# A change to a kernel

A Trainium2 kernel in raw Bass. Each change is traced through the code before it is run; then its result is given, and at the end why.

## The inputs

From the reference program:

~~~python
D_MODEL = 2048
BATCH = 1
SEQ = 256
DEPTH = 1
GRID_W = 64
CTX_LEN = 256
N_MOD = 6
RMS_EPS = 1e-6
RWKV_HEAD = 64
RWKV_DIM = D_MODEL
RWKV_HEADS = RWKV_DIM // RWKV_HEAD
N_DIR = 2
DECAY_LORA = 96
ICLR_LORA = 96
GATE_LORA = 256
LNX_EPS = 64e-5
GMLP_DIM = D_MODEL // 2
CHUNK = 128
GMLP_GROUPS = 8
GMLP_GROUP_CH = GMLP_DIM // GMLP_GROUPS
LN_EPS = 1e-5
D_FF = 5632
OFF_K = RWKV_DIM
OFF_V = 2 * RWKV_DIM
OFF_DEC = 3 * RWKV_DIM
OFF_ICLR = OFF_DEC + N_DIR * DECAY_LORA
OFF_GATE = OFF_ICLR + N_DIR * ICLR_LORA
RWKV_COLS = OFF_GATE + GATE_LORA
OFF_GATES = RWKV_COLS + 2 * GMLP_DIM
IN_COLS = OFF_GATES + 2 * D_MODEL
kernel_name = "hybrid_rwkv7_chunkmlp_convffn_dit_layer"
~~~

The reference program's inputs, by name, type and shape:

~~~text
x: float32 [1, 256, 2048]
c: float32 [1, 2048]
ctx: float32 [1, 256, 2048]
c_ctx: float32 [2048]
w_mod: float32 [1, 2048, 12288]
b_mod: float32 [1, 12288]
g_pre1: float32 [1, 2048]
g_post1: float32 [1, 2048]
g_pre2: float32 [1, 2048]
g_post2: float32 [1, 2048]
w_in: float32 [1, 2048, 12928]
conv_rwkv: float32 [1, 3, 6784]
w0: float32 [1, 2, 2048]
w_decay_up: float32 [1, 2, 96, 2048]
a0: float32 [1, 2, 2048]
w_iclr_up: float32 [1, 2, 96, 2048]
w_gate_up: float32 [1, 256, 2048]
k_k: float32 [1, 2048]
k_a: float32 [1, 2048]
r_k: float32 [1, 32, 64]
lnx_g: float32 [1, 2048]
lnx_b: float32 [1, 2048]
ln_v_g: float32 [1, 1024]
ln_v_b: float32 [1, 1024]
w_spatial: float32 [1, 8, 128, 128]
b_spatial: float32 [1, 8, 128]
w_proj_a: float32 [1, 2048, 2048]
w_proj_b: float32 [1, 1024, 2048]
w_out: float32 [1, 2048, 2048]
w_up: float32 [1, 2048, 11264]
conv_ffn: float32 [1, 3, 3, 11264]
w_down: float32 [1, 5632, 2048]
~~~

## The kernel

This version passes the check below. Parts that the changes do not touch are left out, as marked.

~~~python
from contextlib import ExitStack
import numpy as np
# ... lines 3 to 8 stand in the diff
D = 2048
KT = D // P
T = 256
TT = 512
HEAD = 64
C = 64
NCH = TT // C
PAIRS = D // P
LORA = 96
G = 1024
GG = G // P
FF = 5632
FT = FF // P
GRID = 64
ROWS = T // GRID
NMOD = 6 * KT
REG = KT * P
LEVELS = 6
# ... lines 27 to 36 left out
PK, PR, PV, PW0, PA0, PKK, PKA, PRK, PLG, PLB, PHW0, PHA0, PHKA, POKA = 0, 3, 6, 9, 11, 13, 14, 15, 16, 17, 18, 20, 22, 23
NPAR = 18
NPARX = 24
# ... lines 40 to 45 stand in the diff
        if name == phase:
            return total
        total = [a + b for a, b in zip(total, n)]
    raise ValueError(phase)
def layer_kernel(nc, io):
    ctx = ExitStack()
    with ctx:
        def sb(name, *shape):
            return ctx.enter_context(nc.sbuf_tensor(name, list(shape), F32))
        def bank(name):
# ... lines 56 to 64 stand in the diff
        score_mask = sb("score_mask", P, 2, P)
        off_mask = sb("off_mask", P, 2, LEVELS, C)
        eye2 = sb("eye2", P, C)
        scan_mask = sb("scan_mask", P, TT)
        modT = sb("modT", P, NMOD, 2)
# ... lines 70 to 84 left out
        rstd = sb("rstd", P, TT)
        gcol = sb("gcol", P, KT, 2)
        used = [0]
        def view(*shape):
            n = int(np.prod(shape))
            v = arena[:, used[0]:used[0] + n]
            used[0] += n
            assert used[0] <= ARENA, used
            if len(shape) == 1:
                return v
            names = "abcd"[:len(shape)]
            return v.rearrange("p (" + " ".join(names) + ") -> p " + " ".join(names),
                               **{k: s for k, s in zip(names, shape)})
# ... lines 98 to 123 left out
        yd = [view(T) for _ in range(2)]
        mod_sb = arena[:, used[0] - 2 * T:used[0]].rearrange("p (a b) -> p a b", b=P)
        rhs_sb = [view(C) for _ in range(2)]
        ST = [[view(HEAD) for _ in range(2)] for _ in range(2)]
# ... lines 128 to 136 stand in the diff
        bn = view(2, 2, 6)
        mv = view(2, 2)
        vrs = view(2)
# ... lines 140 to 162 stand in the diff
        loaded = [sem(f"region{r}_loaded") for r in range(4)]
        used = [sem(f"region{r}_used") for r in range(4)]
        consts_ld = sem("consts_loaded")
        x_ld = sem("x_loaded")
        seen = sem("waits_seen")
        act_step = sem("scalar_steps")
        dve_step = sem("vector_steps")
# ... lines 170 to 181 left out
        h_rdy = sem("h_latents_ready")
# ... lines 183 to 209 left out
        yr_ld = sem("rwkv_out_reloaded")
# ... lines 211 to 229 left out
        dev_rdy = sem("deviation_ready")
        dev2_rdy = sem("deviation_squares_ready")
# ... lines 232 to 237 stand in the diff
        vc_rdy = sem("gmlp_v_normed")
        gs_ps = sem("gmlp_spatial_done")
        gu_act = sem("gmlp_u_gelu_done")
        yg_rdy = sem("gmlp_out_ready")
        me_act = sem("merge_gates_ready")
        m_rdy = sem("merged_ready")
        o_sb = sem("w_out_copied")
        xr_ld = sem("x_reloaded")
        up_mid = sem("up_centre_tap_done")
        up_cv = sem("up_conv_done")
        up_act = sem("silu_done")
        ff_rdy = sem("ff_ready")
        dn_sb = sem("down_copied")
# ... lines 251 to 253 left out
        out_rdy = sem("output_ready")
        stored = sem("output_stored")
        def product_count(r, phase, k, i, per):
            return i * per + (loads_before(phase)[r] + k + 2)
        K_, R_, W0, A0, SSQ, W1, A1, V_ = range(8)
        SLOT = (K_, R_, V_)
        def item_count(i, n):
# ... lines 261 to 266 stand in the diff
            return v.rearrange("p (c t) -> p c t", t=C)
        class Steps:
            def __init__(self, eng, s):
                self.eng, self.sem, self.base, self.n, self.seen = eng, s, 0, 0, 0
                self.fixed = 0
            def tick(self, ins):
                ins.then_inc(self.sem, 1)
                self.n += 1
                return self.n
            def need(self, n):
                if n > self.seen:
                    self.eng.wait_ge(self.sem, self.base + n)
                    self.seen = n
            def enter(self, i, per):
                self.fixed += self.n
                self.base = i * per + self.fixed
                self.n = self.seen = 0
                self.per = per
            def straight(self):
                self.fixed += self.n
                self.base = self.fixed
                self.n = self.seen = 0
            def leave(self, passes):
                assert self.n == self.per, (self.n, self.per)
                self.fixed += self.per * passes
                self.base = self.fixed
                self.n = self.seen = 0
        def lora_tile(n):
            return lora_act[0:LORA, n] if n < 4 else gate_act[:, n - 4]
        four = [PB[0], PB[1], CH[0], CH[1]]
# ... lines 297 to 304 left out
        def _(sp):
# ... lines 306 to 331 left out
            def body(i, more):
                for k in range(4):
                    load(3, "pair", k, i, 4,
                         io["w_mod"][bass.ds(i * 4 + 32 + k, 1)].rearrange("a p n -> (a p) n"))
                    if k == 0 and more == 2:
                        load_head(0, i + 2)
                    if k == 0 and more >= 1:
                        sp.wait_ge(gb_ps, i + 1)
                        load_lora(i + 1)
                    if k == 0 and more == 2:
                        load_head(1, i + 2)
                if more == 2:
                    load_head(2, i + 2)
# ... lines 345 to 351 left out
            sp.wait_ge(pair_done, PAIRS + 1)
            sp.dma_start(vrow[:], io["lnv"].partition_broadcast(P)).then_inc(late_ld, 16)
            sp.dma_start(bsp[:], io["b_spatial"].partition_broadcast(P)).then_inc(late_ld, 16)
            sp.dma_start(wsp[:], io["w_spatial"]).then_inc(late_ld, 16)
            sp.dma_start(conv_all, io["conv_ffn"]).then_inc(cw_ld, 16)
            sp.wait_ge(yr_stored, 16 * PAIRS)
            sp.dma_start(yr, io["yr"]).then_inc(yr_ld, 16)
# ... lines 359 to 369 left out
            sp.wait_ge(m_rdy, KT + 1)
            sp.dma_start(xT[:], io["xT_all"][:, :, 0:T]).then_inc(xr_ld, 16)
            with sp.Fori(0, FT // 2) as i:
                for r in range(4):
                    load(r, "up", 0, i, 1, io["w_up"][bass.ds(i * 4 + r, 1)].rearrange("a p n -> (a p) n"))
            with sp.Fori(0, KT) as i:
                for r in range(4):
# ... lines 377 to 383 stand in the diff
            mm = nc.tensor.matmul
            def region(r, phase, k, i, per):
                pe.wait_ge(loaded[r], i * (16 * per) + 16 * (loads_before(phase)[r] + k + 1))
            def tile(r, kt, m=P):
                return ring[:, r, kt * m:(kt + 1) * m]
            def small():
                pe.sem_inc(seen, 1)
            for r in range(4):
                pe.sem_inc(used[r], 1)
            pe.sem_inc(proj_ps, 1)
            pe.sem_inc(pair_done, 1)
            pe.sem_inc(rs_rdy, 1)
            pe.sem_inc(kr_cp, 2)
            pe.sem_inc(yr_free, 1)
            def mod_tile(r, psum, n):
# ... lines 399 to 402 left out
                last.then_inc(used[r], 1)
# ... lines 404 to 415 left out
            pe.sem_inc(mod_cp, 1)
            pe.sem_inc(mod_rdy, 1)
            pe.sem_inc(mod_sum, 1)
# ... lines 419 to 473 left out
            def body(i, more):
# ... lines 475 to 487 left out
                for d in range(2):
# ... lines 489 to 508 left out
                    for ch in range(NCH):
                        for h in range(2):
                            rows, orow = slice(64 * h, 64 * h + 64), slice(64 - 64 * h, 128 - 64 * h)
# ... lines 512 to 555 left out
                for s in range(NCH):
                    if more >= 1 and 1 <= s <= 6:
                        project(i + 1, 2, s + 9, s + 10)
                    for d in range(2):
# ... lines 560 to 565 left out
                        for h in range(2):
                            rows, orow = slice(64 * h, 64 * h + 64), slice(64 - 64 * h, 128 - 64 * h)
# ... lines 568 to 612 left out
                mm(Q[0][:, 0:T], blk[:, :], ra, start=True, stop=True).then_inc(mean_ps, 1)
# ... lines 614 to 616 left out
                mm(Q[1][:, 0:T], blk[:, :], rb, start=True, stop=True).then_inc(var_ps, 1)
# ... lines 618 to 629 left out
            for h in range(2):
                for r in range(4):
                    region(r, "gv", h, 0, 0)
                    for k in range(4):
                        kt = 4 * r + k
                        for n in range(2):
# ... lines 636 to 650 stand in the diff
                        last = mm(CH[r % 2][:, n * P:(n + 1) * P], vcur[r % 2][:, n],
# ... lines 652 to 670 stand in the diff
            def add_square(src, first=False, last=False):
                m = mm(Q[0][:, 0:T], ones[:, :], src, start=first, stop=last)
                if last:
# ... lines 674 to 683 stand in the diff
                        add_square(sq[:, bass.ds(i * 4 + r - 1, 1), :].rearrange("p a b -> p (a b)"),
                                   first=first and r == 1)
            out_four(0, True)
            with pe.Fori(1, 4) as i:
                out_four(i, False)
            pe.wait_ge(o_sb, KT + 4)
            add_square(sq[:, KT - 1, :], last=True)
            for kt in range(KT):
                pe.wait_ge(sqt_rdy, kt + 1)
                add_square(sq[:, kt, :], first=kt == 0, last=kt == KT - 1)
            pe.sem_inc(up_cv, 2)
# ... lines 695 to 720 stand in the diff
                        add_square(sqd[1 - q], first=first)
            down_two(0, True)
            with pe.Fori(1, KT // 2) as i:
                down_two(i, False)
            pe.wait_ge(dn_sb, KT + 2)
            add_square(sqd[1], last=True)
        @block.scalar
        def _(act):
            A = Steps(act, act_step)
            f = nc.scalar.activation
            def product(r, phase, k, i, per):
                act.wait_ge(used[r], product_count(r, phase, k, i, per))
# ... lines 733 to 740 left out
            f(x_sq, hT[:], ACT.Square).then_inc(sq_rdy, 1)
            def mod_copy(i):
                product(3, "mod", 0, i, 1)
                act.wait_ge(mod_sum, i + 1)
                f(mod_sb, Q[0][:, :].rearrange("p (a b) -> p a b", b=P), ACT.Copy).then_inc(mod_cp, 1)
# ... lines 746 to 751 left out
            for kt in range(KT):
                f(hT[:, kt, T:TT], hT[:, kt, T:TT], ACT.Identity, scale=gcol[:, kt, 1:2],
                  bias=modT[:, kt, 1:2]).then_inc(hc_rdy, 1)
            for n in range(6):
                m = LORA if n < 4 else P
                product(n % 4, "lora", n // 4, 0, 0)
                f(lora_tile(n), PB[n % 2][0:m, :], ACT.Identity, scale=conv_lora[0:m, n, 1:2]).then_inc(lo_mid, 1)
# ... lines 759 to 797 left out
            def body(i, more):
                act.wait_ge(pair_done, i + 1)
                if more >= 1:
                    fetch(par_a, i + 1)
                act.wait_ge(vt_ps, i + 1)
                for h in range(2):
                    hr = slice(64 * h, 64 * h + 64)
                    last = f(VU[0][hr, :, h], chunks(CH[0][hr, :]), ACT.Copy)
                last.then_inc(vt_sb, 1)
                act.wait_ge(gb_ps, i + 1)
                act.wait_ge(bonv_rdy, i + 1)
                f(gT, CH[1][:, T:2 * T], ACT.Copy).then_inc(g_rdy, 1)
                for d in range(2):
                    for s in range(2):
                        act.wait_ge(xt_ps, i * 4 + 2 * d + s + 1)
                        f(XT[d][:, 4 * s:4 * s + 4], Q[2 * s + 1][:, :].rearrange("p (c n) -> p c n", c=4),
                          ACT.Copy).then_inc(xt_sb, 1)
                if more >= 1:
                    act.wait_ge(x_rdy, i * 2 + 2)
                    centre(i + 1, 1, par_a)
                    inputs(i + 1)
                product(3, "pair", 3, i, 4)
                f(mod_sb, CH[1][:, :].rearrange("p (a b) -> p a b", b=P), ACT.Copy).then_inc(mod_cp, 1)
                for s in range(NCH):
                    act.wait_ge(rhs_ps[1], i * NCH + s + 1)
                    f(rhs_sb[1], CH[1][:, 0:C], ACT.Copy).then_inc(rhs_cp[1], 1)
                    for d in range(2):
                        act.wait_ge(u_ps[d], i * NCH + s + 1)
                        f(VU[d][0:64, chunk_at(d, s), 1], CH[d][0:64, C:2 * C], ACT.Copy, scale=-1.0).then_inc(u_sb[d][1], 1)
                    if s >= 4:
                        for d in range(2):
                            ch = chunk_at(d, s)
                            act.wait_ge(y_ps[d], i * 4 + s - 3)
                            f(yd[d][:, ch * C:(ch + 1) * C], Q[2 * d][:, 0:C], ACT.Copy).then_inc(y_sb[d], 1)
                    if more >= 1 and s == NCH - 2:
                        centre(i + 1, 2, par_a)
                if more == 2:
                    act.wait_ge(x_rdy, i * 2 + 4)
                    fetch(par_ak, i + 2)
                    centre(i + 2, 0, par_ak)
                act.wait_ge(dev_rdy, i + 1)
                f(rb, ra, ACT.Square).then_inc(dev2_rdy, 1)
                act.wait_ge(var_ps, i + 1)
                A.need(A.tick(f(rb, Q[1][:, 0:T], ACT.Ln, scale=1.0 / HEAD, bias=scal[:, 2:3])))
                f(rb, rb, ACT.Exp, scale=-0.5).then_inc(rs_rdy, 1)
            with act.Fori(0, PAIRS - 2) as i:
                A.enter(i, 6)
                body(i, 2)
            A.leave(PAIRS - 2)
# ... lines 847 to 903 stand in the diff
            V = Steps(dve, dve_step)
            tt, ts, stt = nc.vector.tensor_tensor, nc.vector.tensor_scalar, nc.vector.scalar_tensor_tensor
            def product(r, phase, k, i, per):
                dve.wait_ge(used[r], product_count(r, phase, k, i, per))
            def flow(*ins):
                for x in ins:
                    V.need(V.tick(x))
# ... lines 911 to 914 left out
            ts(paramx[:, :, POKA:POKA + 1], params[:, :, PKA:PKA + 1], -0.5, 1.0, ALU.mult, ALU.add).then_inc(par_rdy, 1)
# ... lines 916 to 920 left out
            tt(csilp[:, :, 0:2], csil[:], cvec[:], ALU.mult).then_inc(csil_rdy, 1)
# ... lines 922 to 924 left out
            def mod_add(i):
                dve.wait_ge(mod_sum, i + 2)
                mod_out(Q[2][:, 0:8], i * 4).then_inc(mod_rdy, 1)
# ... lines 928 to 935 left out
            stt(gcol[:], modT[:, KT:2 * KT, :], 1.0, deep(gains[:, 0, :], 2), ALU.add, ALU.mult).then_inc(gcol_rdy, 1)
            dve.wait_ge(gcol_rdy, 1)
            for kt in range(KT):
                ts(hT[:, kt, 0:T], hT[:, kt, 0:T], gcol[:, kt, 0:1], modT[:, kt, 0:1], ALU.mult, ALU.add).then_inc(h_rdy, 1)
# ... lines 940 to 1008 left out
            def body(i, more):
# ... lines 1010 to 1084 left out
                tt(ra, yd[0], yd[1], ALU.add).then_inc(ysum_rdy, 1)
# ... lines 1086 to 1089 left out
                stt(ra, Q[0][:, 0:T], -1.0 / HEAD, ra, ALU.mult, ALU.add).then_inc(dev_rdy, 1)
# ... lines 1091 to 1097 left out
                tt(yr_out, ra, gT, ALU.mult).then_inc(pair_done, 1)
# ... lines 1099 to 1109 left out
            with dve.Fori(0, PAIRS - 2) as i:
                V.enter(i, BODY_STEPS)
                body(i, 2)
            V.leave(PAIRS - 2)
# ... lines 1114 to 1119 stand in the diff
                    m = V.tick(nc.vector.bn_stats(bn[:, n, h, :], vg[:, n, h * 512:(h + 1) * 512]))
            V.need(m)
            for n in range(2):
                nc.vector.bn_aggr(mv[:, n, :], bn[:, n].rearrange("p a b -> p (a b)")).then_inc(gv_st, 1)
            dve.wait_ge(gv_rs, 1)
# ... lines 1125 to 1156 stand in the diff
                m = [0] * KT
                for kt in range(KT + 1):
                    if kt < KT:
                        m[kt] = V.tick(stt(mixT[:, kt, :], mixT[:, kt, :], gcol[:, kt, 0:1], rstd[:, 0:T], ALU.mult, ALU.mult))
                    if kt:
                        V.need(m[kt - 1])
                        tt(out[:, kt - 1, :], xT[:, kt - 1, :], mixT[:, kt - 1, :], ALU.add).then_inc(done, 1)
            dve.wait_ge(xr_ld, 16)
# ... lines 1165 to 1206 stand in the diff
                pool.wait_ge(pair_done, i + 1)
                pool.wait_ge(x_rdy, i * 2 + 2)
                pool.sem_inc(seen, 1)
# ... lines 1210 to 1213 left out
                pool.sem_inc(seen, 1)
                nc.gpsimd.tensor_copy(VU[1][0:64, :, 0], VU[0][0:64, :, 0]).then_inc(vt_low, 1)
                nc.gpsimd.tensor_copy(VU[1][64:128, :, 1], VU[0][64:128, :, 1]).then_inc(vt_all, 1)
                pool.wait_ge(pair_done, i + 2)
                pool.sem_inc(seen, 1)
# ... lines 1219 to 1224 stand in the diff
def columns(v):
    v = v.reshape(v.shape[:-1] + (-1, P))
# ... lines 1227 to 1241 left out
def host_layout(a):
# ... lines 1243 to 1258 left out
    up = np.zeros((PAIRS, P, 6, P), w.dtype)
# ... lines 1260 to 1264 left out
    cv = a["conv_rwkv"][0]
# ... lines 1266 to 1293 left out
def kernel(**inputs):
# ... lines 1295 to 1298 left out
    io = {k: nc.dram_tensor(k + "_dram", v.shape, F32, kind="ExternalInput").ap() for k, v in arrays.items()}
    io["outT"] = nc.dram_tensor("out_dram", (P, KT, T), F32, kind="ExternalOutput").ap()
    io["yr"] = nc.dram_tensor("yr_scratch", (P, KT, T), F32).ap()
# ... lines 1302 to 1305 left out
~~~

## The check

Each version is built for the chip and then run in the instruction-level simulator with its race detector on. The run must end, and the outputs must be finite and agree with the reference within bounds. A version can fail by a data race, a semaphore race, a deadlock, NaN or inf, wrong values, a read of memory that it has not written, or a refusal by the build. The simulator fills memory that was never written with NaN and refuses most reads of bytes that still belong to an earlier tile. The race detector takes semaphore waits and drains, with what follows from them, as order. Queue order serves between TensorE's matmuls and transposes, except in the row-tile case below; on another engine it does not order a compute instruction's write after an earlier compute instruction's read, whatever the distance. It also counts as data races, when nothing orders them, two engines on one PSUM bank and 32-partition quadrant, reads included; two matmuls from different row tiles of one tiling mode into one bank and quadrant; and two Pool instructions in which different Q7 cores both read or both write the same 16 partitions, the cores being counted from each operand's start partition. A wait on an engine's compute instruction covers its earlier compute instructions. Most reads of SBUF or PSUM bytes last written under another tensor's name are refused, padding included.

## Change 1, to the kernel above

~~~diff
--- before.py
+++ after.py
@@ -3,6 +3,7 @@
 import concourse.bass as bass
 from concourse import mybir
 F32 = mybir.dt.float32
+F32R = mybir.dt.float32r
 ALU = mybir.AluOpType
 ACT = mybir.ActivationFunctionType
 P = 128
@@ -40,6 +41,11 @@
 PHASES = [("mod", (8, 8, 8, 8)), ("lora", (2, 2, 1, 1)), ("pair", (PAIRS, PAIRS, PAIRS, 4 * PAIRS)),
           ("gv", (2, 2, 2, 2)), ("gu", (2, 2, 2, 2)), ("merge", (KT,) * 4), ("out", (4,) * 4),
           ("up", (FT // 2,) * 4), ("down", (KT,) * 4)]
+SPLIT = {"gu": 0, "merge": GG, "out": GG + 4 * KT, "up": GG + 5 * KT, "down": GG + 5 * KT + 2 * FT}
+def width(phase, r):
+    if phase == "down":
+        return FT // 4 * P
+    return G if (phase, r) == ("merge", 3) else REG
 def loads_before(phase):
     total = [0, 0, 0, 0]
     for name, n in PHASES:
@@ -56,9 +62,14 @@
             return ctx.enter_context(nc.psum_tensor(name, [P, 512], F32))
         def sem(name):
             return ctx.enter_context(nc.semaphore(name))
+        at_ring = (nc.sbuf_base + 31) // 32 * 32
         ring = sb("ring", P, 4, REG)
+        at_hT = nc.sbuf_base
         hT = sb("hT", P, KT, TT)
+        at_arena = nc.sbuf_base
         arena = sb("arena", P, ARENA)
+        def rounded(name, base, offset, *shape):
+            return nc.alloc_sbuf_tensor_at(name, [P, *shape], F32R, offset=base + 4 * offset)
         ident = sb("ident", P, P)
         ones = sb("ones", P, P)
         blk = sb("blk", P, P)
@@ -128,9 +139,14 @@
         STw = [view(HEAD) for _ in range(2)]
         ra, rb, rc, yr_out = view(T), view(T), view(T), view(T)
         x_sq = arena[:, 8192:8192 + KT * TT].rearrange("p (a b) -> p a b", a=KT)
-        used[0] = 0
-        yg = view(GG, T)
-        vg = view(2, G)
+        def at(offset, *shape):
+            used[0] = offset
+            return view(*shape)
+        xT = at(0, KT, T)
+        yg_hi, yg_lo = at(0, GG, T), view(GG, T)
+        w_hi = at(KT * T, 2, REG)
+        FFA = KT * T + 2 * REG
+        vg = at(FFA, 2, G)
         vrow = view(2, G)
         bsp = view(GG, P)
         wsp = view(GG, P)
@@ -140,23 +156,41 @@
         ug = [view(T) for _ in range(2)]
         vcur = [view(2, P) for _ in range(2)]
         ssp = [view(T) for _ in range(2)]
+        assert used[0] <= FFA + 2 * KT * T
+        m_hi, m_lo = at(FFA, KT, T), view(KT, T)
+        sq = view(KT, T)
+        h_hi = at(FFA + 2 * KT * T, KT, T)
+        h_lo = hT[:, :, T:TT]
+        yr, yr_hi = view(KT, T), view(KT, T)
         sga, sgb = view(T), view(T)
         mta, mtb = view(T), view(T)
-        assert used[0] <= 12288
-        yr = arena[:, 12288:12288 + KT * T].rearrange("p (a b) -> p a b", a=KT)
-        used[0] = 0
-        xT = view(KT, T)
-        mixT = view(KT, T)
-        sq = view(KT, T)
-        used[0] = 2 * KT * T
-        ffT = view(FT, T)
+        assert used[0] <= FFA + 2 * FT * T
+        ff_hi, ff_lo = at(FFA, FT, T), view(FT, T)
+        conv_all = view(FT // 2, 4, 9)
         convw_a, convw_v = view(4, 9), view(4, 9)
-        cv = [view(T) for _ in range(4)]
-        sil = [view(T) for _ in range(2)]
         sqd = [view(T) for _ in range(2)]
-        mT = arena[:, 22000:22000 + KT * T].rearrange("p (a b) -> p a b", a=KT)
-        conv_all = arena[:, 26200:26200 + FT // 2 * 36].rearrange("p (a b c) -> p a b c", b=4, c=9)
-        h2T = hT[:, :, T:TT]
+        off_flat = off_mask[:].rearrange("p a b c -> p (a b c)")
+        cv = [off_flat[:, n * T:(n + 1) * T] for n in range(3)] + [scan_mask[:, 0:T]]
+        sil = [scan_mask[:, T:2 * T], score_mask[:].rearrange("p a b -> p (a b)")]
+        mixT = hT[:, :, 0:T]
+        x_out = w_hi.rearrange("p a b -> p (a b)").rearrange("p (a b) -> p a b", a=KT)
+        h2_lo, h2_hi = hT[:, :, 0:T], hT[:, :, T:TT]
+        w_hi_r = rounded("w_hi_r", at_arena, KT * T, 2, REG)
+        w_lo_r = rounded("w_lo_r", at_ring, 0, 4, REG)
+        yg_hi_r = rounded("yg_hi_r", at_arena, 0, GG, T)
+        yg_lo_r = rounded("yg_lo_r", at_arena, GG * T, GG, T)
+        m_hi_r = rounded("m_hi_r", at_arena, FFA, KT, T)
+        m_lo_r = rounded("m_lo_r", at_arena, FFA + KT * T, KT, T)
+        h_hi_r = rounded("h_hi_r", at_arena, FFA + 2 * KT * T, KT, T)
+        yr_lo_r = rounded("yr_lo_r", at_arena, FFA + 3 * KT * T, KT, T)
+        yr_hi_r = rounded("yr_hi_r", at_arena, FFA + 4 * KT * T, KT, T)
+        ff_hi_r = rounded("ff_hi_r", at_arena, FFA, FT, T)
+        ff_lo_r = rounded("ff_lo_r", at_arena, FFA + FT * T, FT, T)
+        hT_r = rounded("hT_r", at_hT, 0, KT, TT)
+        h_lo_r = hT_r[:, :, T:TT]
+        def as_f32(v):
+            return v.bitcast(F32)
+        h2_lo_r, h2_hi_r = hT_r[:, :, 0:T], hT_r[:, :, T:TT]
         PB = [bank("PB0"), bank("PB1")]
         CH = [bank("CH0"), bank("CH1")]
         Q = [bank(f"Q{n}") for n in range(4)]
@@ -232,6 +266,16 @@
         var_ps = sem("variance_done")
         rs_rdy = sem("readout_rstd_ready")
         late_ld = sem("late_constants_loaded")
+        hi_rdy = sem("weight_high_ready")
+        lo_rdy = sem("weight_low_ready")
+        hh_rdy = sem("h_high_ready")
+        hl_rdy = sem("h_low_ready")
+        yrh_rdy = sem("rwkv_high_ready")
+        yrl_rdy = sem("rwkv_low_ready")
+        pool_hi = sem("activation_high_ready")
+        pool_lo = sem("activation_low_ready")
+        h2_raw = sem("h2_ready")
+        h2h_rdy = sem("h2_high_ready")
         gv_act = sem("gmlp_v_gelu_done")
         gv_st = sem("gmlp_v_stats")
         gv_rs = sem("gmlp_v_rstd")
@@ -261,6 +305,8 @@
             return i * 4 + (n // 2 + 2)
         def proj_count(i, n):
             return i * 5 + n
+        def split_count(phase, i, r):
+            return i * 4 + (SPLIT[phase] + r + 1)
         def seg(v):
             return v.rearrange("p (s t) -> p s t", s=2)
         def chunks(v):
@@ -377,7 +423,7 @@
                     load(r, "down", 0, i, 1, io["w_down"][bass.ds(i * 4 + r, 1)].rearrange("a p n -> (a p) n"))
             for g in range(4):
                 sp.wait_ge(out_rdy, 4 * g + 4)
-                sp.dma_start(io["outT"][:, 4 * g:4 * g + 4, :], mixT[:, 4 * g:4 * g + 4, :]).then_inc(stored, 16)
+                sp.dma_start(io["outT"][:, 4 * g:4 * g + 4, :], x_out[:, 4 * g:4 * g + 4, :]).then_inc(stored, 16)
             sp.wait_ge(stored, 64)
         @block.tensor
         def _(pe):
@@ -636,15 +682,24 @@
                             last = mm(Q[2 * h + n][:, :], hT[:, kt, n * P:(n + 1) * P],
                                       ring[:, r, k * 512:(k + 1) * 512], start=(kt == 0), stop=(kt == KT - 1))
                     last.then_inc(used[r], 1)
+            def split_tile(phase, i, r):
+                pe.wait_ge(lo_rdy, split_count(phase, i, r))
+            def exact(out, r, k, hi, lo, start, stop):
+                cols = slice(k * P, (k + 1) * P)
+                mm(out, w_hi_r[:, r % 2, cols], hi, start=start, stop=False)
+                mm(out, w_hi_r[:, r % 2, cols], lo, start=False, stop=False)
+                return mm(out, w_lo_r[:, r, cols], hi, start=False, stop=stop)
             pe.wait_ge(late_ld, 48)
+            pe.wait_ge(hh_rdy, 1)
+            pe.wait_ge(hl_rdy, 1)
             pe.sem_inc(yg_rdy, 2)
             pe.sem_inc(gs_ps, 2)
             with pe.Fori(0, 2) as i:
                 for r in range(4):
-                    region(r, "gu", 0, i, 1)
+                    split_tile("gu", i, r)
                     pe.wait_ge(yg_rdy, i * 4 + r + 1)
                     for kt in range(KT):
-                        last = mm(PB[r % 2][:, 0:T], tile(r, kt), hT[:, kt, 0:T], start=(kt == 0), stop=(kt == KT - 1))
+                        last = exact(PB[r % 2][:, 0:T], r, kt, h_hi_r[:, kt], h_lo_r[:, kt], kt == 0, kt == KT - 1)
                     last.then_inc(used[r], 1)
                     pe.wait_ge(vc_rdy, i * 4 + r + 1)
                     for n in range(2):
@@ -652,19 +707,20 @@
                                   wsp[:, bass.ds(i * 4 + r, 1), :].rearrange("p a b -> p (a b)"), start=True, stop=True)
                     last.then_inc(gs_ps, 1)
             pe.wait_ge(yg_rdy, GG + 2)
-            pe.wait_ge(yr_ld, 16)
+            pe.wait_ge(yrl_rdy, 1)
+            pe.wait_ge(pool_lo, GG)
             pe.sem_inc(me_act, 2)
             pe.sem_inc(m_rdy, 1)
             with pe.Fori(0, KT) as i:
                 for r in range(4):
-                    region(r, "merge", 0, i, 1)
+                    split_tile("merge", i, r)
                     if r < 2:
                         pe.wait_ge(me_act, i * 2 + r + 1)
                     else:
                         pe.wait_ge(m_rdy, i + 1)
-                    src, n = ((hT, KT), (hT, KT), (yr, KT), (yg, GG))[r]
+                    hi, lo, n = ((h_hi_r, h_lo_r, KT), (h_hi_r, h_lo_r, KT), (yr_hi_r, yr_lo_r, KT), (yg_hi_r, yg_lo_r, GG))[r]
                     for kt in range(n):
-                        last = mm(Q[r][:, 0:T], tile(r, kt), src[:, kt, 0:T], start=(kt == 0), stop=(kt == n - 1))
+                        last = exact(Q[r][:, 0:T], r, kt, hi[:, kt], lo[:, kt], kt == 0, kt == n - 1)
                     last.then_inc(used[r], 1)
             pe.wait_ge(m_rdy, KT + 1)
             pe.sem_inc(o_sb, 4)
@@ -674,10 +730,12 @@
                     m.then_inc(ssq_ps, 1)
             def out_four(i, first):
                 for r in range(4):
-                    region(r, "out", 0, i, 1)
+                    split_tile("out", i, r)
                     pe.wait_ge(o_sb, i * 4 + r + 1)
                     for kt in range(KT):
-                        last = mm(four[r][:, 0:T], tile(r, kt), mT[:, kt, :], start=(kt == 0), stop=(kt == KT - 1))
+                        if first and r == 0:
+                            pe.wait_ge(pool_lo, GG + kt + 1)
+                        last = exact(four[r][:, 0:T], r, kt, m_hi_r[:, kt], m_lo_r[:, kt], kt == 0, kt == KT - 1)
                     last.then_inc(used[r], 1)
                     if r or not first:
                         pe.wait_ge(o_sb, i * 4 + r + 4)
@@ -695,26 +753,26 @@
             pe.sem_inc(ff_rdy, 2)
             def up_four(i, first):
                 for r in range(4):
-                    region(r, "up", 0, i, 1)
+                    split_tile("up", i, r)
                     pe.wait_ge(up_cv, i * 2 + 1 + r // 2)
                     for kt in range(KT):
                         if first and r == 0:
                             pe.wait_ge(h_rdy, KT + kt + 1)
-                        last = mm(four[r][:, 0:T], tile(r, kt), h2T[:, kt, :], start=(kt == 0), stop=(kt == KT - 1))
+                        last = exact(four[r][:, 0:T], r, kt, h2_hi_r[:, kt], h2_lo_r[:, kt], kt == 0, kt == KT - 1)
                     last.then_inc(used[r], 1)
             up_four(0, True)
             with pe.Fori(1, FT // 2) as i:
                 up_four(i, False)
-            pe.wait_ge(ff_rdy, FT + 2)
+            pe.wait_ge(pool_lo, GG + KT + FT)
             pe.sem_inc(dn_sb, 2)
             def down_two(i, first):
                 for q in range(2):
                     pe.wait_ge(dn_sb, i * 2 + q + 1)
                     for r in range(4):
-                        region(r, "down", q, i, 2)
+                        split_tile("down", i * 2 + q, r)
                         for k in range(FT // 4):
                             kt = r * (FT // 4) + k
-                            last = mm(Q[2 + q][:, 0:T], tile(r, k), ffT[:, kt, :], start=(kt == 0), stop=(kt == FT - 1))
+                            last = exact(Q[2 + q][:, 0:T], r, k, ff_hi_r[:, kt], ff_lo_r[:, kt], kt == 0, kt == FT - 1)
                         last.then_inc(used[r], 1)
                     if q or not first:
                         pe.wait_ge(dn_sb, i * 2 + q + 2)
@@ -847,57 +905,117 @@
             body(PAIRS - 2, 1)
             body(PAIRS - 1, 0)
             act.wait_ge(pair_done, PAIRS + 1)
+            f(h_hi_r[:, :, :], hT[:, :, 0:T], ACT.Copy).then_inc(hh_rdy, 1)
+            def high(phase, i, r):
+                i, r = (i, r) if r < 4 else (i + 1, r - 4)
+                act.wait_ge(loaded[r], i * 16 + 16 * (loads_before(phase)[r] + 1))
+                if r < 2:
+                    act.wait_ge(used[r + 2], i + (loads_before(phase)[r + 2] + 1))
+                else:
+                    act.wait_ge(used[r - 2], i + (loads_before(phase)[r - 2] + 2))
+                n = width(phase, r)
+                f(w_hi_r[:, r % 2, 0:n], ring[:, r, 0:n], ACT.Copy).then_inc(hi_rdy, 1)
+            def highs(phase, i, r, n, then):
+                if i == n - 1 and r >= 2 if isinstance(i, int) else False:
+                    if then:
+                        high(then, 0, r - 2)
+                else:
+                    high(phase, i, r + 2)
+            def fours(n, body, first=0):
+                for i in range(first):
+                    body(i)
+                with act.Fori(first, n - 1) as i:
+                    body(i)
+                body(n - 1)
             for h in range(2):
                 product(3, "gv", h, 0, 0)
                 for n in range(2):
                     f(vg[:, n, h * 512:(h + 1) * 512], Q[2 * h + n][:, :], ACT.Gelu).then_inc(gv_act, 1)
+            high("gu", 0, 0)
+            high("gu", 0, 1)
             act.wait_ge(gv_st, 2)
             A.need(A.tick(f(vrs, mv[:, :, 1], ACT.Ln, bias=scal[:, 1:2])))
             f(vrs, vrs, ACT.Exp, scale=-0.5).then_inc(gv_rs, 1)
             act.preload_act_table(ACT.Gelu)
-            with act.Fori(0, 2) as i:
-                for r in range(4):
+            def gu_four(i):
+                for r in range(4):
+                    highs("gu", i, r, 2, "merge")
                     act.wait_ge(yg_rdy, i * 4 + r + 1)
                     product(r, "gu", 0, i, 1)
                     f(ug[r % 2], PB[r % 2][:, 0:T], ACT.Gelu).then_inc(gu_act, 1)
+                    if isinstance(i, int) and (i, r) == (0, 0):
+                        act.wait_ge(yr_ld, 16)
+                        f(yr_hi_r[:, :, :], yr, ACT.Copy).then_inc(yrh_rdy, 1)
+            gu_four(0)
+            gu_four(1)
             act.preload_act_table(ACT.Sigmoid)
-            with act.Fori(0, KT) as i:
+            def merge_four(i):
                 act.wait_ge(m_rdy, i + 1)
-                for r, o in ((0, sga), (1, sgb)):
-                    product(r, "merge", 0, i, 1)
-                    f(o, Q[r][:, 0:T], ACT.Sigmoid).then_inc(me_act, 1)
-            act.wait_ge(m_rdy, KT + 1)
-            with act.Fori(0, 4) as i:
-                for r in range(4):
+                for r in range(4):
+                    highs("merge", i, r, KT, "out")
+                    if r < 2:
+                        product(r, "merge", 0, i, 1)
+                        f((sga, sgb)[r], Q[r][:, 0:T], ACT.Sigmoid).then_inc(me_act, 1)
+            fours(KT, merge_four)
+            def out_four(i):
+                for r in range(4):
+                    highs("out", i, r, 4, "up")
                     product(r, "out", 0, i, 1)
-                    at = bass.ds(i * 4 + r, 1)
-                    f(mixT[:, at, :].rearrange("p a b -> p (a b)"), four[r][:, 0:T], ACT.Copy)
-                    f(sq[:, at, :].rearrange("p a b -> p (a b)"), four[r][:, 0:T], ACT.Square).then_inc(o_sb, 1)
+                    to = bass.ds(i * 4 + r, 1)
+                    f(mixT[:, to, :].rearrange("p a b -> p (a b)"), four[r][:, 0:T], ACT.Copy)
+                    f(sq[:, to, :].rearrange("p a b -> p (a b)"), four[r][:, 0:T], ACT.Square).then_inc(o_sb, 1)
+            fours(4, out_four)
             rms(2, rstd[:, 0:T], Q[0][:, 0:T], T)
             for kt in range(KT):
                 act.wait_ge(x1_rdy, kt + 1)
                 f(sq[:, kt, :], xT[:, kt, :], ACT.Square).then_inc(sqt_rdy, 1)
             rms(3, rstd[:, 0:T], Q[0][:, 0:T], T)
+            for kt in range(KT):
+                act.wait_ge(h2_raw, kt + 1)
+                f(h2_hi_r[:, kt], h2_lo[:, kt], ACT.Copy).then_inc(h2h_rdy, 1)
             act.preload_act_table(ACT.Silu)
             act.wait_ge(cw_ld, 16)
             A.straight()
-            with act.Fori(0, FT // 2) as i:
-                A.enter(i, 1)
+            def silu(i, j):
+                act.wait_ge(up_cv, i * 2 + j + 3)
+                f(sil[j], cv[2 * j], ACT.Silu).then_inc(up_act, 1)
+            def up_four(i, first=False):
+                if not first:
+                    act.wait_ge(up_mid, i * 4)
                 A.need(A.tick(f(convw_a, conv_all[:, bass.ds(i, 1)].rearrange("p a m n -> p (a m) n"), ACT.Copy)))
                 for r in range(4):
+                    highs("up", i, r, FT // 2, "down")
                     product(r, "up", 0, i, 1)
                     if r % 2 == 0:
                         act.wait_ge(ff_rdy, i * 2 + r // 2 + 1)
                     f(cv[r], four[r][:, 0:T], ACT.Identity, scale=convw_a[:, r, 4:5]).then_inc(up_mid, 1)
-                for j in range(2):
-                    act.wait_ge(up_cv, i * 2 + j + 3)
-                    f(sil[j], cv[2 * j], ACT.Silu).then_inc(up_act, 1)
-            A.leave(FT // 2)
-            with act.Fori(0, KT // 2) as i:
-                for q in range(2):
-                    product(3, "down", q, i, 2)
-                    f(mixT[:, bass.ds(i * 2 + q, 1), :].rearrange("p a b -> p (a b)"), Q[2 + q][:, 0:T], ACT.Copy)
-                    f(sqd[q], Q[2 + q][:, 0:T], ACT.Square).then_inc(dn_sb, 1)
+                    if r == 1 and not first:
+                        silu(i - 1, 1)
+                    if r == 3:
+                        silu(i, 0)
+            up_four(0, True)
+            A.straight()
+            with act.Fori(1, FT // 2 - 1) as i:
+                A.enter(i - 1, 1)
+                up_four(i)
+            A.leave(FT // 2 - 2)
+            up_four(FT // 2 - 1)
+            silu(FT // 2 - 1, 1)
+            def down_one(i, q, last=False):
+                for r in range(4):
+                    if r < 2 or not last:
+                        k, to = (q, r + 2) if r < 2 else (q + 1, r - 2)
+                        act.wait_ge(loaded[to], i * 32 + 16 * (loads_before("down")[to] + k + 1))
+                        act.wait_ge(used[r], i * 2 + (loads_before("down")[r] + q + 2))
+                        f(w_hi_r[:, r % 2, 0:FT // 4 * P], ring[:, to, 0:FT // 4 * P], ACT.Copy).then_inc(hi_rdy, 1)
+                product(3, "down", q, i, 2)
+                f(mixT[:, bass.ds(i * 2 + q, 1), :].rearrange("p a b -> p (a b)"), Q[2 + q][:, 0:T], ACT.Copy)
+                f(sqd[q], Q[2 + q][:, 0:T], ACT.Square).then_inc(dn_sb, 1)
+            with act.Fori(0, KT // 2 - 1) as i:
+                down_one(i, 0)
+                down_one(i, 1)
+            down_one(KT // 2 - 1, 0)
+            down_one(KT // 2 - 1, 1, True)
             rms(4, rstd[:, 0:T], Q[0][:, 0:T], T)
         @block.vector
         def _(dve):
@@ -1114,6 +1232,20 @@
             body(PAIRS - 2, 1)
             body(PAIRS - 1, 0)
             dve.wait_ge(pair_done, PAIRS + 1)
+            dve.wait_ge(hh_rdy, 1)
+            tt(h_lo_r, hT[:, :, 0:T], as_f32(h_hi_r[:, :, :]), ALU.subtract).then_inc(hl_rdy, 1)
+            def low(phase, i, r):
+                dve.wait_ge(hi_rdy, split_count(phase, i, r))
+                r, n = r % 4, width(phase, r % 4)
+                tt(w_lo_r[:, r, 0:n], ring[:, r, 0:n], as_f32(w_hi_r[:, r % 2, 0:n]), ALU.subtract).then_inc(lo_rdy, 1)
+            def lows(phase, i, r, n, then):
+                if isinstance(i, int) and i == n - 1 and r >= 2:
+                    if then:
+                        low(then, 0, r - 2)
+                else:
+                    low(phase, i, r + 2)
+            low("gu", 0, 0)
+            low("gu", 0, 1)
             dve.wait_ge(gv_act, 4)
             for n in range(2):
                 for h in range(2):
@@ -1125,32 +1257,44 @@
             for n in range(2):
                 flow(ts(vg[:, n], vg[:, n], mv[:, n, 0:1], vrs[:, n:n + 1], ALU.subtract, ALU.mult))
             dve.wait_ge(late_ld, 48)
-            with dve.Fori(0, 2) as i:
-                V.enter(i, 8)
-                for r in range(4):
-                    at = (i * 4 + r) * P
+            for i in range(2):
+                for r in range(4):
+                    to = slice((i * 4 + r) * P, (i * 4 + r + 1) * P)
                     dve.wait_ge(gs_ps, i * 4 + r + 1)
-                    flow(tt(vcur[r % 2], vg[:, :, bass.ds(at, P)],
-                            vrow[:, 0, bass.ds(at, P)][:, None, :].to_broadcast([P, 2, P]), ALU.mult))
-                    tt(vcur[r % 2], vcur[r % 2], vrow[:, 1, bass.ds(at, P)][:, None, :].to_broadcast([P, 2, P]),
+                    flow(tt(vcur[r % 2], vg[:, :, to], vrow[:, 0, to][:, None, :].to_broadcast([P, 2, P]), ALU.mult))
+                    tt(vcur[r % 2], vcur[r % 2], vrow[:, 1, to][:, None, :].to_broadcast([P, 2, P]),
                        ALU.add).then_inc(vc_rdy, 1)
+                    lows("gu", i, r, 2, "merge")
                     dve.wait_ge(gs_ps, i * 4 + r + 3)
                     flow(tt(ssp[r % 2].rearrange("p (a b) -> p a b", a=2),
                             CH[r % 2][:, 0:T].rearrange("p (a b) -> p a b", a=2),
-                            bsp[:, bass.ds(i * 4 + r, 1), :].to_broadcast([P, 2, P]), ALU.add))
+                            bsp[:, i * 4 + r:i * 4 + r + 1, :].to_broadcast([P, 2, P]), ALU.add))
                     dve.wait_ge(gu_act, i * 4 + r + 1)
-                    tt(yg[:, bass.ds(i * 4 + r, 1), :].rearrange("p a b -> p (a b)"), ssp[r % 2], ug[r % 2],
-                       ALU.mult).then_inc(yg_rdy, 1)
-            V.leave(2)
-            with dve.Fori(0, KT) as i:
+                    tt(yg_lo[:, i * 4 + r, :], ssp[r % 2], ug[r % 2], ALU.mult).then_inc(yg_rdy, 1)
+                    if (i, r) == (0, 1):
+                        dve.wait_ge(yrh_rdy, 1)
+                        tt(yr_lo_r[:, :, :], yr, as_f32(yr_hi_r[:, :, :]), ALU.subtract).then_inc(yrl_rdy, 1)
+            def merge_four(i):
+                for r in range(4):
+                    lows("merge", i, r, KT, "out")
+                    if r >= 2:
+                        o, g = ((mta, sga), (mtb, sgb))[r - 2]
+                        product(r, "merge", 0, i, 1)
+                        dve.wait_ge(me_act, i * 2 + r + 1)
+                        m = V.tick(tt(o, g, Q[r][:, 0:T], ALU.mult))
+                V.need(m)
+                tt(m_lo[:, bass.ds(i, 1), :].rearrange("p a b -> p (a b)"), mta, mtb, ALU.add).then_inc(m_rdy, 1)
+            V.straight()
+            with dve.Fori(0, KT - 1) as i:
                 V.enter(i, 2)
-                for r, o, g in ((2, mta, sga), (3, mtb, sgb)):
-                    product(r, "merge", 0, i, 1)
-                    dve.wait_ge(me_act, i * 2 + r + 1)
-                    m = V.tick(tt(o, g, Q[r][:, 0:T], ALU.mult))
-                V.need(m)
-                tt(mT[:, bass.ds(i, 1), :].rearrange("p a b -> p (a b)"), mta, mtb, ALU.add).then_inc(m_rdy, 1)
-            V.leave(KT)
+                merge_four(i)
+            V.leave(KT - 1)
+            merge_four(KT - 1)
+            with dve.Fori(0, 3) as i:
+                for r in range(4):
+                    low("out", i, r + 2)
+            for r in range(4):
+                lows("out", 3, r, 4, "up")
             def normed_residual(n, gain, at, out, done):
                 flow(tt(gcol[:, :, 0], modT[:, at:at + KT, 0], gains[:, gain, :], ALU.mult))
                 dve.wait_ge(rstd_rdy, n)
@@ -1165,42 +1309,81 @@
             stt(gcol[:, :, 1], modT[:, 4 * KT:5 * KT, 0], 1.0, gains[:, 2, :], ALU.add, ALU.mult)
             normed_residual(2, 1, 2 * KT, xT, x1_rdy)
             dve.wait_ge(rstd_rdy, 3)
-            for kt in range(KT + 1):
+            for kt in range(KT + 2):
                 if kt < KT:
-                    m1 = V.tick(stt(h2T[:, kt, :], xT[:, kt, :], gcol[:, kt, 1:2], rstd[:, 0:T], ALU.mult, ALU.mult))
-                if kt:
+                    m1 = V.tick(stt(h2_lo[:, kt, :], xT[:, kt, :], gcol[:, kt, 1:2], rstd[:, 0:T], ALU.mult, ALU.mult))
+                if 1 <= kt <= KT:
                     V.need(m0)
-                    ts(h2T[:, kt - 1, :], h2T[:, kt - 1, :], modT[:, 3 * KT + kt - 1, 0:1], None, ALU.add).then_inc(h_rdy, 1)
+                    ts(h2_lo[:, kt - 1, :], h2_lo[:, kt - 1, :], modT[:, 3 * KT + kt - 1, 0:1], None, ALU.add).then_inc(h2_raw, 1)
+                if kt >= 2:
+                    dve.wait_ge(h2h_rdy, kt - 1)
+                    tt(h2_lo_r[:, kt - 2], h2_lo[:, kt - 2], as_f32(h2_hi_r[:, kt - 2]), ALU.subtract).then_inc(h_rdy, 1)
                 m0 = m1
             def grid(v):
                 return v.rearrange("p (r c) -> p r c", r=ROWS)
             side = [(a, b) for a in (-1, 0, 1) for b in (-1, 0, 1) if (a, b) != (0, 0)]
+            def taps(i, j, half, prev):
+                if half == 0:
+                    dve.wait_ge(up_mid, i * 4 + 2 * j + 2)
+                for n in range(4 * half, 4 * half + 4):
+                    a, b = side[n]
+                    for q in range(2):
+                        r = 2 * j + q
+                        orow, irow = slice(max(0, -a), ROWS - max(0, a)), slice(max(0, a), ROWS - max(0, -a))
+                        ocol, icol = slice(max(0, -b), GRID - max(0, b)), slice(max(0, b), GRID - max(0, -b))
+                        if n:
+                            V.need(prev[q])
+                        w = 3 * (a + 1) + b + 1
+                        last = stt(grid(cv[r])[:, orow, ocol], grid(four[r][:, 0:T])[:, irow, icol],
+                                   convw_v[:, r, w:w + 1], grid(cv[r])[:, orow, ocol], ALU.mult, ALU.add)
+                        if (n, q) != (7, 1):
+                            prev[q] = V.tick(last)
+                if half:
+                    last.then_inc(up_cv, 1)
+                return prev
+            def gated(i, j):
+                dve.wait_ge(up_act, i * 2 + j + 1)
+                tt(ff_lo[:, bass.ds(i * 2 + j, 1), :].rearrange("p a b -> p (a b)"), sil[j], cv[2 * j + 1],
+                   ALU.mult).then_inc(ff_rdy, 1)
+            def up_four(i, carry):
+                lows("up", i, 0, FT // 2, "down")
+                if carry is not None:
+                    dve.wait_ge(dve_step, V.base)
+                    taps(i - 1, 1, 1, carry)
+                lows("up", i, 1, FT // 2, "down")
+                if carry is not None:
+                    dve.wait_ge(up_cv, i * 2 + 2)
+                V.need(V.tick(nc.vector.tensor_copy(convw_v, conv_all[:, bass.ds(i, 1)].rearrange("p a m n -> p (a m) n"))))
+                prev = taps(i, 0, 0, [0, 0])
+                if carry is not None:
+                    gated(i - 1, 1)
+                lows("up", i, 2, FT // 2, "down")
+                taps(i, 0, 1, prev)
+                lows("up", i, 3, FT // 2, "down")
+                prev = taps(i, 1, 0, [0, 0])
+                gated(i, 0)
+                return prev
             dve.wait_ge(cw_ld, 16)
-            with dve.Fori(0, FT // 2) as i:
-                V.enter(i, 31)
-                V.need(V.tick(nc.vector.tensor_copy(convw_v, conv_all[:, bass.ds(i, 1)].rearrange("p a m n -> p (a m) n"))))
-                for j in range(2):
-                    dve.wait_ge(up_mid, i * 4 + 2 * j + 2)
-                    prev = [0, 0]
-                    for n, (a, b) in enumerate(side):
-                        for q in range(2):
-                            r = 2 * j + q
-                            orow, irow = slice(max(0, -a), ROWS - max(0, a)), slice(max(0, a), ROWS - max(0, -a))
-                            ocol, icol = slice(max(0, -b), GRID - max(0, b)), slice(max(0, b), GRID - max(0, -b))
-                            if n:
-                                V.need(prev[q])
-                            w = 3 * (a + 1) + b + 1
-                            last = stt(grid(cv[r])[:, orow, ocol], grid(four[r][:, 0:T])[:, irow, icol],
-                                       convw_v[:, r, w:w + 1], grid(cv[r])[:, orow, ocol], ALU.mult, ALU.add)
-                            if (n, q) != (7, 1):
-                                prev[q] = V.tick(last)
-                    last.then_inc(up_cv, 1)
-                for j in range(2):
-                    dve.wait_ge(up_act, i * 2 + j + 1)
-                    tt(ffT[:, bass.ds(i * 2 + j, 1), :].rearrange("p a b -> p (a b)"), sil[j], cv[2 * j + 1],
-                       ALU.mult).then_inc(ff_rdy, 1)
-            V.leave(FT // 2)
-            normed_residual(4, 3, 5 * KT, mixT, out_rdy)
+            V.straight()
+            up_four(0, None)
+            V.straight()
+            with dve.Fori(1, FT // 2 - 1) as i:
+                V.enter(i - 1, 31)
+                up_four(i, [0, 0])
+            V.leave(FT // 2 - 2)
+            prev = up_four(FT // 2 - 1, [0, 0])
+            taps(FT // 2 - 1, 1, 1, prev)
+            gated(FT // 2 - 1, 1)
+            def low_down(i, k):
+                dve.wait_ge(hi_rdy, i * 8 + (SPLIT["down"] + k + 3))
+                r, n = (k + 2) % 4, FT // 4 * P
+                tt(w_lo_r[:, r, 0:n], ring[:, r, 0:n], as_f32(w_hi_r[:, r % 2, 0:n]), ALU.subtract).then_inc(lo_rdy, 1)
+            with dve.Fori(0, KT // 2 - 1) as i:
+                for k in range(8):
+                    low_down(i, k)
+            for k in range(6):
+                low_down(KT // 2 - 1, k)
+            normed_residual(4, 3, 5 * KT, x_out, out_rdy)
         @block.gpsimd
         def _(pool):
             with pool.Fori(0, PAIRS) as i:
@@ -1219,6 +1402,22 @@
                 pool.dma_start(io["yr"][:, bass.ds(i, 1), :].rearrange("p a b -> p (a b)"), yr_out).then_inc(yr_stored, 16)
                 pool.wait_ge(yr_stored, i * 16 + 16)
                 pool.sem_inc(yr_free, 1)
+            def split(ready, count, lo, hi_r, lo_r, i, n):
+                lo, hi_r, lo_r = (one(v, i) for v in (lo, hi_r, lo_r))
+                pool.wait_ge(ready, count)
+                pool.sem_inc(seen, 1)
+                nc.gpsimd.tensor_copy(hi_r, lo).then_inc(pool_hi, 1)
+                pool.wait_ge(pool_hi, n)
+                pool.sem_inc(seen, 1)
+                nc.gpsimd.tensor_tensor(lo_r, lo, as_f32(hi_r), ALU.subtract).then_inc(pool_lo, 1)
+            def one(v, i):
+                return v[:, bass.ds(i, 1), :].rearrange("p a b -> p (a b)")
+            with pool.Fori(0, GG) as i:
+                split(yg_rdy, i + 3, yg_lo, yg_hi_r, yg_lo_r, i, i + 1)
+            with pool.Fori(0, KT) as i:
+                split(m_rdy, i + 2, m_lo, m_hi_r, m_lo_r, i, i + (GG + 1))
+            with pool.Fori(0, FT) as i:
+                split(ff_rdy, i + 3, ff_lo, ff_hi_r, ff_lo_r, i, i + (GG + KT + 1))
 def tiles(w):
     k, n = w.shape
     return w.reshape(k // P, P, n // P, P).transpose(2, 1, 0, 3).reshape(n // P, P, -1)
~~~

### Trace

1. Hunks in order.
- `F32R`, `SPLIT`, `width`, `rounded`: float32r tensors aliasing `ring`, `hT`, `arena`.
- New arena layout; `cv` and `sil` move into the mask tensors; `mixT` moves into `hT`; `x_out` lies on `w_hi`.
- Ten semaphores and `split_count`.
- SP stores from `x_out`.
- PE: `exact` issues three matmuls per tile; `region` becomes a `lo_rdy` wait; new `pool_lo` waits.
- ACT: `high` copies two tiles ahead; its `m_rdy` wait before "out" is removed; `silu` is skewed.
- DVE: `low` subtractions, unrolled "gu", pipelined `taps`.
- Pool: three `split` loops.

2. Arena extent, in elements. `FFA`=8192. `vg` starts at 8192 and `ssp` ends at 15902 ≤ 16384. `h_hi` 16384, `yr` 20480, `yr_hi` 24576, `mtb` ends at 29696 ≤ 30720. These match the `rounded` offsets. `conv_all` 30720–31512, `sqd` ends at 32096. Does `assert used[0] <= ARENA` hold? The old printed layout shows only ARENA ≥ 26992. `ARENA` is left out and the diff does not alter it, so this stays open. No new SBUF is allocated. `off_mask` holds 2·6·64 = 768 = three `cv` tiles.

3. Last store of `yr_out`. `h_hi_r` and the `conv_all` load wait on `pair_done` only, while Pool's DMA may still read `yr_out`. Its offset follows from views that are left out; an overlap cannot be established. The reload of `yr` keeps `yr_stored`.

4. Names. Who writes each buffer before its first read?
- `ring`: the load; `high` and `low` read it before `w_lo_r` overwrites it; widths 1024 and 1408 equal the columns the old matmuls read.
- `h_lo_r`, `h_hi_r`, `yr_*_r`: whole-tensor writes, read after `hh_rdy`, `hl_rdy`, `yrl_rdy`.
- `yg_lo`, `m_lo`, `ff_lo`: DVE writes under `arena`, Pool reads under `arena`, then writes the `_r` names that PE reads.
- `sq`, `xT`, `x_out`: rewritten under `arena` first. `mixT` is rewritten under `hT` in "down".
"gv" reads `hT` columns 0:256 only, apart from `h_lo_r` at 256:512. Every read finds its own name.

5. Split counts. Tiles: gu 8, merge 64, out 16, up 88, giving 0, 8, 72, 88, 176, as in `SPLIT`. "down" has 64 tiles: two come from the last "up" trip and `low_down` gives 7·8+6 = 62; ACT gives 15·4+2 = 62. `low_down(0,0)` waits 179, region 2; `low_down(7,5)` waits 240, region 3. PE's last wait is 15·4+176+4 = 240. The counts agree.

6. `w_hi` slot reuse. `high(i,r≥2)` waits `used[r-2]` ≥ i+base+2, the product (i,r-2). `high(i,r<2)` waits `used[r+2]` ≥ i+base+1, the product (i-1,r+2). That product followed `lo_rdy`, so DVE's read of the slot is covered too. `down_one` waits `used[r]` for tile 2i+q, and `r%2` equals `to%2`. The reload of a ring region waits inside `load`, which is left out and unchanged; `used` still comes from the last matmul, behind `hi_rdy` and `lo_rdy`.

7. "gu" and "merge", can they stall? DVE waits `hi_rdy` 1, 2 before `gv_act`; ACT issues the four Gelus, then both highs, needing nothing from DVE. At (0,0) ACT's `high(0,2)` needs product (0,0): `lo_rdy` 1, `yg_rdy` 1 from the preset 2. At (0,2) `high(1,0)` needs product (0,2): `lo_rdy` 3 and `yg_rdy` 3, both from DVE's r=0. In merge trip i ACT waits `m_rdy` i+1; DVE's trip i-1 needs only highs from ACT's trip i-1. `mta` is rewritten after `me_act` 2i+3, which follows that `m_rdy`. `m_lo[0]` at 12288 overwrites `bsp` after a product behind `yg_rdy` 10. Progress and order both hold.

8. Removed `act.wait_ge(m_rdy, KT + 1)`. `product(r,"out")` follows PE's own `m_rdy` 17 wait. `sq` overlays `h_hi`, last read by earlier matmuls, and `mixT` overlays bytes read before `hl_rdy`. The `xT` load over `yg` waits `m_rdy` 17, behind product (15,3). Tile (0,0) waits `pool_lo` 9 to 24. The wait is implied.

9. `h2`. `h2_lo[kt]` overwrites `mixT`, which DVE itself read; `rstd_rdy` 3 follows `x1_rdy` 16 through `sqt_rdy`. The chain `h2_raw` → ACT → `h2h_rdy` kt-1 → `h_rdy` gives 17 to 32, the values PE waits for.

10. "up", trip i. With presets of 2, `up_cv` reaches 2i+3 at `taps(i,0,1)` and 2i+2 at `taps(i-1,1,1)`; `ff_rdy` reaches 2i+1 at `gated(i-1,0)` and 2i+2 at `gated(i-1,1)`.
- ACT r=0 needs `gated(i-1,0)`, the end of DVE's previous trip.
- `silu(i-1,1)` needs 2i+2, issued after `low(i,2)`, whose high came at r=0.
- r=2 needs `gated(i-1,1)`: `low(i,3)`, `up_mid` 4i+2 and `up_act` 2i all come at r=1.
- `silu(i,0)` needs 2i+3, after `low(i+1,0)`, whose high came at r=2.
No cycle appears at i=0, 10 or 21. `sil[1]` is rewritten after `ff_rdy` 2i+1, which covers `gated(i-2,1)`. `convw_a` waits `up_mid` 4i and `convw_v` waits `up_cv` 2i+2. ACT reads a bank after its product, which waited `up_cv`; DVE reads it after `up_mid`. The Trainium skill's page "PSUM — Partial Sum Buffer" says even two readers on one bank collide; these waits keep them apart.

11. Ticks. DVE with carry: 7+1+8+7+8 = 31, the value in `V.enter`; trip 0 has 24, absorbed by `straight`. `wait_ge(dve_step, V.base)` covers the carried taps, so `[0, 0]` is safe. Both loops run 20 trips, equal to `leave(FT // 2 - 2)`. Merge ticks 2 over 15 trips.

12. Pool. It waits `yg_rdy` i+3, `m_rdy` i+2, `ff_rdy` i+3, each needing the preset plus DVE's write i. `pool_hi` separates copy and subtraction, all operands are SBUF from partition 0, and the final `pool_lo` is 8+16+44 = 68, PE's wait. `ff_hi` and `ff_lo` overlay `m` and `sq`, whose readers precede the "up" matmuls. `x_out` is written after `rstd_rdy` 4, behind the last matmul.

13. Operands and values. Each group sets `start` on its first matmul only. The sum hi·hi + hi·lo + lo·hi drops one second-order term. Float32r elements are 4 bytes and aligned. On float32r outputs of ScalarE, VectorE and GpSimd, and on an output aliasing its input under another name, the Trainium skill does not say; this stays open.

14. Weighing. The printed lines show no certain fault. Possible ones, in the order met: a build refusal over `ARENA` or float32r operands, then a race on `yr_out`; the first and last rest on lines left out. The riskiest new access is ACT's overwrite of a `w_hi_r` slot, closed by `act.wait_ge(used[r - 2], ...)` and `act.wait_ge(used[r + 2], ...)`. The forecast is a pass.

Verdict before the run: it passes the check (chance of passing: 62 in 100).

### Result

The version passed the check.

## Why change 1 passed

A near version read memory that it had not written, or went out of bounds:

~~~text
RuntimeError: Attempt to read data for sbuf tensor arena (id: 8) accessed memory that's potentially conflicting with
  - h_hi_r_55 (line 72, 
~~~

From that version to this one (the hunks that bear on the fault; 5 others are left out):

~~~diff
--- before.py
+++ after.py
@@ -189,4 +189,6 @@
         hT_r = rounded("hT_r", at_hT, 0, KT, TT)
         h_lo_r = hT_r[:, :, T:TT]
+        def as_f32(v):
+            return v.bitcast(F32)
         h2_lo_r, h2_hi_r = hT_r[:, :, 0:T], hT_r[:, :, T:TT]
         PB = [bank("PB0"), bank("PB1")]
@@ -1232,9 +1234,9 @@
             dve.wait_ge(pair_done, PAIRS + 1)
             dve.wait_ge(hh_rdy, 1)
-            tt(h_lo_r, hT[:, :, 0:T], h_hi, ALU.subtract).then_inc(hl_rdy, 1)
+            tt(h_lo_r, hT[:, :, 0:T], as_f32(h_hi_r[:, :, :]), ALU.subtract).then_inc(hl_rdy, 1)
             def low(phase, i, r):
                 dve.wait_ge(hi_rdy, split_count(phase, i, r))
                 r, n = r % 4, width(phase, r % 4)
-                tt(w_lo_r[:, r, 0:n], ring[:, r, 0:n], w_hi[:, r % 2, 0:n], ALU.subtract).then_inc(lo_rdy, 1)
+                tt(w_lo_r[:, r, 0:n], ring[:, r, 0:n], as_f32(w_hi_r[:, r % 2, 0:n]), ALU.subtract).then_inc(lo_rdy, 1)
             def lows(phase, i, r, n, then):
                 if isinstance(i, int) and i == n - 1 and r >= 2:
~~~

The change lays float32r tensors from `rounded` over bytes that `arena`, `ring` and `hT` also name. The deciding rule comes from the check, not from a skill page: most reads of SBUF or PSUM bytes last written under another tensor's name are refused.

The exposed place is the read-back of a high part. ScalarE writes `f(h_hi_r[:, :, :], hT[:, :, 0:T], ACT.Copy)` at arena elements 16384 to 20480, and VectorE then subtracts that value. The near version subtracted `h_hi`, the `arena` view of the same bytes. Its message reports a read of `arena` conflicting with `h_hi_r_55`; the reader is not named, but the only printed read of `h_hi` is `tt(h_lo_r, hT[:, :, 0:T], h_hi, ALU.subtract)`. The wait on `hh_rdy` stands in both versions, so order was not the fault.

This version reads `as_f32(h_hi_r[:, :, :])`. The pass shows that `v.bitcast(F32)` is accepted as a read under the writer's name. `low` reads `as_f32(w_hi_r[:, r % 2, 0:n])` for the same reason; that the `w_hi` form would also be refused is not run.

In the other direction, `ring` is read by `high` and `low` only after a fresh load under its own name. Both names address the same bytes, so the refusal concerns the checker; float32r behaviour on a chip is not run.

The trace in hindsight. The forecast was right. Step 4 decided it by matching readers to writers' names, though it never quoted `as_f32` and skipped the read-back of `w_hi_r`; step 14 ranked slot reuse, not names, as the riskiest access.

Step 7 is false in "needs only highs from ACT's trip i-1": VectorE's merge trip also waits `me_act` at `i * 2 + r + 1` for two Sigmoids and waits on two products. The Sigmoids come from that same ScalarE trip, so progress holds. Step 8 is incomplete in "`mixT` overlays bytes read before `hl_rdy`": the "gv" matmuls read the same `hT` columns with no order to `hl_rdy`, and it is ScalarE's wait on their own product, `product(3, "gv", h, 0, 0)`, that covers them, before the later `product(r, "out", 0, i, 1)`.

The pass settles, in the simulator, `ARENA` ≥ 32096 (step 2), the `yr_out` race (step 3) and the float32r outputs (step 13). Steps 2, 3, 6 (`load`), 9 and 12 (`rstd_rdy`) rested on left-out lines.

To carry over. When a change aliases SBUF bytes under a second tensor with `alloc_sbuf_tensor_at`, list every read of those bytes and check that it goes through the tensor that wrote them last, with a `bitcast` where the dtype differs. A semaphore wait does not satisfy this rule of the check.
